# A change to a kernel

A Trainium2 kernel in Tile for eight cores. Each change is traced through the code before it is run; then its result is given, and at the end why.

## The inputs

From the reference program:

~~~python
D_MODEL = 1024
BATCH = 1
SEQ = 512
DEPTH = 1
D_RNN = 1024
RNN_BLOCKS = 4
RNN_BW = D_RNN // RNN_BLOCKS
CONV_W = 4
LRU_C = 8.0
ATT_GROUPS = ((128, 1), (512, 4), (2048, 16))
N_GROUPS = len(ATT_GROUPS)
ATT_HEADS = 8
ATT_HEAD_DIM = 64
ATT_W = ATT_HEADS * ATT_HEAD_DIM
ATT_BLOCK = 128
OFF_XR = 0
OFF_YR = OFF_XR + D_RNN
OFF_Q = OFF_YR + D_RNN
OFF_K = OFF_Q + N_GROUPS * ATT_W
OFF_V = OFF_K + N_GROUPS * ATT_W
OFF_GA = OFF_V + N_GROUPS * ATT_W
OFF_GB = OFF_GA + D_MODEL
N_IN = OFF_GB + D_MODEL
N_EXPERTS = 32
TOP_K = 4
D_FF = D_MODEL
SWIGLU_ALPHA = 1.702
SWIGLU_LIMIT = 7.0
MOE_BLOCK = 128
PLE_DIM = 256
ALPHA = (2.0 * DEPTH) ** 0.25
BETA = (8.0 * DEPTH) ** -0.25
LN_EPS = 1e-5
kernel_name = 'hybrid_rglru_dilated_attn_moe_deepnorm'
_first_inputs = setup_float32
_narrow_inputs = setup_float32
~~~

## The kernel

This version passes the check below. Parts that the changes do not touch are left out, as marked.

~~~python
from contextlib import ExitStack
import numpy as np
import ml_dtypes
import concourse.bass as bass
from concourse import mybir
BF = mybir.dt.bfloat16
I32 = mybir.dt.int32
F32 = mybir.dt.float32
ACT = mybir.ActivationFunctionType
ALU = mybir.AluOpType
AX = mybir.AxisListType
ALPHA = 2.0 ** 0.25
EPS = 1e-5
GROUPS = [list(range(8))]
NEG = -1.0e30
OFF_YR, OFF_Q, OFF_K, OFF_V, OFF_GA, OFF_GB = 1024, 2048, 3584, 5120, 6656, 7680
WBUFS = 16
INFLIGHT = 4
NWARM = 10
CAP = 128
ALL = ("core_a", "core_b", "hbm")
def input_shard_spec():
# ... lines 23 to 37 left out
def _constants():
# ... lines 39 to 43 left out
    cols["iota"] = np.tile(i[None, :], (128, 1))
# ... lines 45 to 53 left out
def kernel(tc, ins, outs):
# ... lines 55 to 62 left out
    with ExitStack() as es:
        cp = es.enter_context(tc.tile_pool(name="cp", bufs=1))
        wp = es.enter_context(tc.tile_pool(name="wp", bufs=WBUFS))
        ex = es.enter_context(tc.tile_pool(name="ex", bufs=1))
        mix = tc.tile_pool(name="mix", bufs=1)
        mx = mix.__enter__()
        ps = tc.tile_pool(name="ps", bufs=4, space=bass.MemoryType.PSUM)
        pp = ps.__enter__()
        def c(name):
            o, n = offs[name]
            return consts[:, o:o + n]
        def f2k(name):
            return mx.tile([128, 512], F32, name=name, tag="f2k", bufs=6)
        def mmt():
            return pp.tile([128, 512], F32, name="mm")
        def tpt():
            return pp.tile([128, 1024], BF, name="tp", tag="mm")
        consts = cp.tile([128, pos], BF, name="consts")
        ident = consts[:, 0:128]
        xs = [mx.tile([128, 1024], BF, name=f"xs{r}", tag="f2k", bufs=6) for r in range(4)]
        x_v = ins["x"][0].rearrange("(i r) d -> i r d", r=4)
        w_in = ins["w_in"][0]
        def load_cols(dst, off, n, eng):
            eng.dma_start(out=dst, in_=w_in[:, bass.ds(off, n)].rearrange("(k p) c -> p k c", p=128))
        vrow = ex.tile([128, 128], BF, name="vrow")
        warm = mx.tile([128, 512], BF, name="warm", tag="f2k", bufs=6)
        nc.vector.memset(warm[:], 0.0)
        vrow2 = mx.tile([128, 128], BF, name="vrow2")
# ... lines 91 to 101 left out
        wxr = mx.tile([128, 8, 256], BF, name="wxr")
        wq01 = mx.tile([128, 8, 128], BF, name="wq01", tag="wz", bufs=3)
        wk01 = mx.tile([128, 8, 128], BF, name="wk01", tag="wz", bufs=3)
        wyr = mx.tile([128, 8, 128], BF, name="wyr", tag="wz", bufs=3)
        wqk2 = mx.tile([128, 8, 128], BF, name="wqk2")
        wv = mx.tile([128, 8, 192], BF, name="wv")
        wga = mx.tile([128, 8, 128], BF, name="wga")
        wgb = mx.tile([128, 8, 128], BF, name="wgb")
        wrg = mx.tile([128, 2, 128], BF, name="wrg")
        wig = mx.tile([128, 2, 128], BF, name="wig")
# ... lines 112 to 129 left out
        def piece(dst, src):
            d = nc.sync.dma_start(out=dst, in_=src)
            if len(flight) >= INFLIGHT:
                tc.add_manual_dep(d.ins, flight[-INFLIGHT].ins.name,
                                  mybir.DependencyInfo(mybir.DependencyClass.Sync, mybir.DependencyReason.DATA),
                                  reason="bulk loads in flight")
            flight.append(d)
        def half(src, q):
            w = wp.tile([128, 8, 512], BF, name="w")
            v = src[:, q * 512:(q + 1) * 512].rearrange("(k p) n -> p k n", p=128)
            for k in range(0, 8, 2):
                piece(w[:, k:k + 2, :], v[:, k:k + 2, :])
            return w
        def big(src):
            return [half(src, q) for q in range(2)]
        def cols_of(w, k, j):
            return w[j // 4][:, k, (j % 4) * 128:(j % 4 + 1) * 128]
        w_rnn = big(ins["w_rnn_out"][0])
        w_att = wp.tile([128, 4, 1024], BF, name="w")
# ... lines 149 to 151 left out
        xr = mx.tile([128, 2, 515], BF, name="xr")
        k0 = mx.tile([128, 512], BF, name="k0")
        k1 = mx.tile([128, 512], BF, name="k1")
# ... lines 155 to 157 left out
        m0 = mx.tile([128, 4, 512], BF, name="m0")
        m1 = mx.tile([128, 128], BF, name="m1")
        nc.gpsimd.memset(m0[:], 0.0)
        nc.gpsimd.memset(m1[:], 0.0)
        fill = nc.gpsimd.to_reg(NEG)
        for r in range(4):
            mv_ = m0[:, r, :].rearrange("p (r j) -> p r j", r=4)
            nc.gpsimd.affine_select(mv_, mv_, [[-1, 4], [-4, 128]], ALU.is_ge, fill, base=r, channel_multiplier=4)
            nc.gpsimd.affine_select(mv_, mv_, [[1, 4], [4, 128]], ALU.is_ge, fill, base=128 - r, channel_multiplier=-4)
        nc.gpsimd.affine_select(m1[:], m1[:], [[-1, 128]], ALU.is_ge, fill, base=0, channel_multiplier=1)
        def own_tokens(dst, src, eng):
            for q in range(2):
                eng.dma_start(out=dst[q * 64:(q + 1) * 64, :], in_=src[:, q * 512:(q + 1) * 512])
        x_own = mx.tile([128, 512], BF, name="x_own")
        own_tokens(x_own, ins["x"][0, bass.ds(pid * 64, 64), :], nc.gpsimd)
        def vec_rows(pool, nm):
            tl = pool.tile([128, 512], BF, name=nm)
            own_tokens(tl, ins[nm][:, :].to_broadcast([64, 1024]), nc.gpsimd)
            return tl
        ln1 = (vec_rows(mx, "ln1_g"), vec_rows(mx, "ln1_b"))
        wr = ex.tile([128, 8, 32], BF, name="wr")
        nc.gpsimd.dma_start(out=wr[:], in_=ins["w_router"][0].rearrange("(k p) e -> p k e", p=128))
        br = ex.tile([1, 32], BF, name="br")
        nc.gpsimd.dma_start(out=br[:], in_=ins["b_router"][:, :])
        mhalf = ex.tile([128, 1], F32, name="mhalf")
        nc.vector.memset(mhalf[:], -0.5)
        quarter = mx.tile([128, 1], F32, name="quarter")
        nc.vector.memset(quarter[:], 0.25)
        ew = [[], [], [], []]
        def load_gate_up(e):
            g_, u_ = ins["w_gate"][0, e], ins["w_up"][0, e]
            g0, u0 = half(g_, 0), half(u_, 0)
            ew[e] += [[g0, half(g_, 1)], [u0, half(u_, 1)]]
        load_gate_up(0)
        load_gate_up(1)
        ew[0].append(big(ins["w_down"][0, 0]))
        vec = mx.tile([128, 13], F32, name="vec")
        sm = mx.tile([128, 8], F32, name="sm")
        diag = mx.tile([128, 8, 128], BF, name="diag")
        xT = mx.tile([128, 8, 512], BF, name="xT")
        xc = mx.tile([128, 2, 512], BF, name="xc")
        qA = mx.tile([128, 512], BF, name="qA")
        qC = mx.tile([64, 512], BF, name="qC")
        k2 = mx.tile([64, 512], BF, name="k2")
        vv = mx.tile([128, 4, 192], BF, name="vv")
        sg = mx.tile([128, 2, 512], BF, name="sg")
        hp = mx.tile([128, 512], BF, name="hp")
        oT = mx.tile([64, 512], BF, name="oT")
        oT_v = oT[:].rearrange("p (i r) -> p r i", r=4)
        def dil(tl, r):
            return tl.rearrange("p (i r) -> p r i", r=4)[:, r, :]
        def zmm(out, wt):
            for k in range(8):
                nc.tensor.matmul(out, lhsT=wt[:, k, :], rhs=xT[:, k, :], start=(k == 0), stop=(k == 7))
        front = tc.manual_schedule(engines={mybir.EngineType.PE, mybir.EngineType.Pool})
        front.__enter__()
        pw = mmt()
        for i in range(NWARM):
            nc.tensor.matmul(pw[:], lhsT=warm[:, 0:128], rhs=warm[:], start=True, stop=True)
        for r in range(4):
            tp = tpt()
# ... lines 219 to 257 left out
        def scores(r):
            s = sc[r] = pp.tile([128, 1024], F32, name="s", bufs=2)
# ... lines 260 to 265 left out
            st = mx.tile([128, 4], F32, name="st", bufs=2)
            nc.vector.tensor_reduce(st[:, 0:1], s[:, 0:768], AX.X, ALU.max)
            nc.vector.tensor_scalar(st[:, 1:2], st[:, 0:1], -0.125, None, ALU.mult)
            pe = mx.tile([128, 768], BF, name="pe", tag="wz", bufs=3)
# ... lines 270 to 273 left out
        def probs_T(r):
            tp = tpt()
            for j in range(6):
                nc.tensor.transpose(tp[:, j * 128:(j + 1) * 128], sc[r][:, j * 128:(j + 1) * 128], ident)
            pt = mx.tile([128, 768], BF, name="pt", tag="wz", bufs=3)
            nc.scalar.copy(pt[:], tp[:, 0:768])
            sc[r] = pt
        def attend(r):
            po = mmt()
            for j in range(6):
                lv = vv[:, j, 0:64] if j < 4 else vv[:, r, (j - 3) * 64:(j - 2) * 64]
                nc.tensor.matmul(po[0:64, 0:128], lhsT=lv, rhs=sc[r][:, j * 128:(j + 1) * 128], start=(j == 0), stop=(j == 5))
            nc.vector.tensor_copy(oT_v[:, r, :], po[0:64, 0:128])
        def merge_gate(i, w):
            pz = mmt()
            zmm(pz[:], w)
            nc.scalar.activation(sg[:, i, :], pz[:], ACT.Tanh, scale=0.5)
            nc.vector.tensor_scalar(sg[:, i, :], sg[:, i, :], 0.5, 0.5, ALU.mult, ALU.add)
        def heat(t, n):
            for i in range(n):
                nc.tensor.matmul(t[:, 0:512], lhsT=ident, rhs=consts[:, 0:512], start=True, stop=True)
# ... lines 295 to 339 left out
        nc.vector.scalar_tensor_tensor(y2[:], y2[:], 1.0, yr[:], ALU.add, ALU.mult)
        nc.vector.scalar_tensor_tensor(hp[:], y2[:], 0.5, hh[:], ALU.mult, ALU.mult)
        merge_gate(1, wgb)
        attend(2)
        probs_T(3)
        ht = pp.tile([128, 1024], F32, name="s", bufs=2)
        heat(ht, 3)
        attend(3)
        g_all = mx.tile([128, 2, 8, 64], BF, name="g_all")
        h_all = mx.tile([128, 8, 64], BF, name="h_all")
        o_all = mx.tile([128, 4, 64], BF, name="o_all")
        with tc.collective(replica_groups=GROUPS, shared_outs=[g_all[:], h_all[:], o_all[:]], sems=4) as cc:
            a2a = "R p (S t) -> S p R t"
            i2 = cc.remote_dma_broadcast_einops(h_all[:], hp[:], remote_sem=cc.sems[2], rearrange=a2a)
            i0 = cc.remote_dma_broadcast_einops(g_all[:, 0], sg[:, 0, :], remote_sem=cc.sems[0], rearrange=a2a)
            i1 = cc.remote_dma_broadcast_einops(g_all[:, 1], sg[:, 1, :], remote_sem=cc.sems[1], rearrange=a2a)
            i3 = cc.remote_dma_broadcast_einops(o_all[:], oT[:], remote_sem=cc.sems[3],
                                                rearrange="R (b a) (S t) -> S (R a) b t", sizes={"a": 16})
            cc.wait_inc(cc.sems[0], i0, acquire=[g_all[:, 0]])
            cc.wait_inc(cc.sems[1], i1, acquire=[g_all[:, 1]])
            cc.wait_inc(cc.sems[2], i2, acquire=[h_all[:]])
            cc.wait_inc(cc.sems[3], i3, acquire=[o_all[:]])
        ya = mmt()
        for j in range(8):
            for k in range(8):
                nc.tensor.matmul(ya[:, j * 64:(j + 1) * 64], lhsT=cols_of(w_rnn, k, j), rhs=h_all[:, k, :],
                                 start=(k == 0), stop=(k == 7))
        t1 = f2k("t1")
        t2 = f2k("t2")
        nc.vector.tensor_mul(t1[:], ya[:], g_all[:, 0].rearrange("p r t -> p (r t)"))
        heat(ht, 10)
        yb = mmt()
        for j in range(8):
            for k in range(4):
                nc.tensor.matmul(yb[:, j * 64:(j + 1) * 64], lhsT=w_att[:, k, j * 128:(j + 1) * 128], rhs=o_all[:, k, :],
                                 start=(k == 0), stop=(k == 3))
        heat(ht, 5)
        mg = mx.tile([128, 8, 64], BF, name="mg")
        for h in range(2):
# ... lines 379 to 381 left out
        pair = ex.tile([128, 128], F32, name="pair")
        nc.vector.tensor_copy(pair[:], c("pair"))
        def by_halves(out, lhs_of, w, n=8, first=True):
            for k in range(n):
                for q in range(2):
                    nc.tensor.matmul(out[q * 64:(q + 1) * 64, :], lhsT=lhs_of(k), rhs=w(k, q),
                                     start=(first and k == 0), stop=(k == n - 1))
        def layer_norm(pool, pq, res, gb, outs_):
            bs = ex.tile([128, 6], F32, name="bs", bufs=2)
            nc.vector.bn_stats(bs[:], res[:])
            mv = ex.tile([128, 8], F32, name="mv", bufs=2)
            nc.vector.bn_aggr(mv[:, 0:2], bs[:])
            nc.vector.tensor_scalar(mv[:, 1:2], mv[:, 1:2], EPS, None, ALU.add)
            nc.tensor.matmul(pq[:, 0:2], lhsT=pair[:], rhs=mv[:, 0:2], start=True, stop=True)
            nc.vector.tensor_copy(mv[:, 2:4], pq[:, 0:2])
            nc.vector.tensor_sub(mv[:, 4:5], mv[:, 0:1], mv[:, 2:3])
            nc.vector.scalar_tensor_tensor(mv[:, 5:6], mv[:, 4:5], mv[:, 4:5], mv[:, 3:4], ALU.mult, ALU.add)
            nc.gpsimd.tensor_tensor(mv[:, 6:7], mv[:, 5:6], mhalf[:], ALU.pow)
            nc.vector.scalar_tensor_tensor(res[:], res[:], mv[:, 2:3], gb[0][:], ALU.subtract, ALU.mult)
            for o in outs_:
                nc.vector.scalar_tensor_tensor(o[:], res[:], mv[:, 6:7], gb[1][:], ALU.mult, ALU.add)
        r1 = ex.tile([128, 512], F32, name="res", bufs=2)
        ph = mmt()
        by_halves(ph, lambda k: mg[:, k, :], lambda k, q: w_out[q][:, k, :])
        nc.vector.scalar_tensor_tensor(r1[:], x_own[:], ALPHA, ph[:], ALU.mult, ALU.add)
        x1 = ex.tile([128, 512], F32, name="x1")
        x1h = ex.tile([128, 512], BF, name="x1h")
        layer_norm(pp, mmt(), r1, ln1, [x1h, x1])
        ps.__exit__(None, None, None)
        mix.__exit__(None, None, None)
        mo = es.enter_context(tc.tile_pool(name="mo", bufs=1, reuse_waits="tile"))
        ps2 = tc.tile_pool(name="ps2", bufs=4, space=bass.MemoryType.PSUM, reuse_waits="tile")
        pp = ps2.__enter__()
        banks = [pp.tile([128, 512], F32, name=f"mm{i}", tag=f"mm{i}", bufs=1) for i in range(4)]
        turn = [0]
        def mm2():
            turn[0] += 1
            return banks[turn[0] % 4]
        def tp2():
            return pp.tile([128, 1024], BF, name="tp", bufs=2)
        for z in banks:
            nc.scalar.mul(z[:], consts[:, 0:512], 0.0)
        x_all = mo.tile([128, 8, 512], BF, name="x_all", tag="land")
        x1l = mo.tile([128, 512], BF, name="x1l")
        nc.vector.tensor_sub(x1l[:], x1[:], x1h[:])
        G = mo.tile([64, 32], BF, name="G")
        G_all = mo.tile([128, 4, 32], BF, name="G_all")
        ccx = tc.collective(replica_groups=GROUPS, shared_outs=[x_all[:], G_all[:]], sems=2)
        cc = ccx.__enter__()
        ix = cc.remote_dma_broadcast_einops(x_all[:], x1h[:], remote_sem=cc.sems[0],
                                            repeat="R (c a) f -> S (R a) c f", sizes={"a": 16})
        xhT = mo.tile([128, 2, 512], BF, name="xhT")
        for i, xx in enumerate((x1h, x1l)):
            tp = tp2()
            for j in range(4):
                nc.tensor.transpose(tp[:, j * 128:(j + 1) * 128], xx[:, j * 128:(j + 1) * 128], ident)
            (nc.vector.tensor_copy if i else nc.scalar.copy)(xhT[:, i, :], tp[:, 0:512])
        pl = mm2()
        nc.tensor.matmul(pl[0:64, 0:32], lhsT=c("ones")[0:1, 0:64], rhs=br[:], start=True, stop=False)
        for i in range(2):
            for j in range(4):
                for q in range(2):
                    nc.tensor.matmul(pl[0:64, 0:32], lhsT=xhT[:, i, j * 128 + q * 64:j * 128 + (q + 1) * 64],
                                     rhs=wr[:, q * 4 + j, :], start=False, stop=(i == 1 and j == 3 and q == 1))
        lg = mo.tile([64, 32], F32, name="lg")
        nc.vector.tensor_copy(lg[:], pl[0:64, 0:32])
        top = mo.tile([64, 8], F32, name="top")
        nc.vector.max(top[:], lg[:])
        msk = mo.tile([64, 32], F32, name="msk")
        nc.vector.tensor_scalar(msk[:], lg[:], top[:, 3:4], None, ALU.is_ge)
        rs = mo.tile([64, 4], F32, name="rs")
        nc.vector.tensor_scalar(rs[:, 0:1], top[:, 0:1], -1.0, None, ALU.mult)
        nc.scalar.activation(lg[:], lg[:], ACT.Exp, bias=rs[:, 0:1])
        nc.vector.tensor_mul(lg[:], lg[:], msk[:])
        nc.vector.tensor_reduce(rs[:, 1:2], lg[:], AX.X, ALU.add)
        nc.vector.reciprocal(rs[:, 2:3], rs[:, 1:2])
        g_made = nc.vector.tensor_scalar(G[:], lg[:], rs[:, 2:3], None, ALU.mult)
        ig = cc.remote_dma_broadcast_einops(G_all[:], G[:], remote_sem=cc.sems[1],
                                            repeat="R (b a) f -> S (R a) b f", sizes={"a": 16})
        at = len(flight)
        load_gate_up(2)
        tc.add_manual_dep(flight[at].ins, g_made.ins.name,
                          mybir.DependencyInfo(mybir.DependencyClass.Sync, mybir.DependencyReason.DATA),
                          reason="gates first")
        ew[1].append(big(ins["w_down"][0, 1]))
        load_gate_up(3)
        ew[2].append(big(ins["w_down"][0, 2]))
        ew[3].append(big(ins["w_down"][0, 3]))
        wple = wp.tile([128, 2, 1024], BF, name="w")
        piece(wple[:], ins["w_ple"][0].rearrange("(k p) n -> p k n", p=128))
        wpg = big(ins["w_ple_gate"][0])
        ln2 = (vec_rows(mo, "ln2_g"), vec_rows(mo, "ln2_b"))
        ln3 = (vec_rows(mo, "ln3_g"), vec_rows(mo, "ln3_b"))
        bd = mo.tile([32, 1024], BF, name="bd")
        nc.gpsimd.dma_start(out=bd[:], in_=ins["b_down"][0])
        bpg = mo.tile([1, 1024], BF, name="bpg")
        nc.gpsimd.dma_start(out=bpg[:], in_=ins["b_ple_gate"][:, :])
        p_own = mo.tile([64, 256], BF, name="p_own")
        nc.gpsimd.dma_start(out=p_own[:], in_=ins["p"][0, 0])
        cc.wait_inc(cc.sems[0], ix, acquire=[x_all[:]])
        cc.wait_inc(cc.sems[1], ig, acquire=[G_all[:]])
        ccx.__exit__(None, None, None)
        GT = mo.tile([32, 64], BF, name="GT")
        tp = tp2()
        nc.tensor.transpose(tp[0:32, 0:64], G[:], ident[0:64, 0:64])
        nc.vector.tensor_copy(GT[:], tp[0:32, 0:64])
        ht = pp.tile([128, 512], F32, name="py", bufs=2)
        heat(ht, 9)
        Gl = mo.tile([128, 4, 4], F32, name="Gl")
        nc.vector.tensor_copy(Gl[:], G_all[:, :, bass.ds(pid * 4, 4)])
        mk = mo.tile([128, 4, 4], BF, name="mk")
        nc.vector.tensor_scalar(mk[:], Gl[:], 0.0, None, ALU.is_gt)
        pc = mm2()
        for b in range(4):
            for b2 in range(b):
                nc.tensor.matmul(pc[:, b * 4:(b + 1) * 4], lhsT=c("ones"), rhs=mk[:, b2, :], start=(b2 == 0), stop=False)
            nc.tensor.matmul(pc[:, b * 4:(b + 1) * 4], lhsT=c("tri"), rhs=mk[:, b, :], start=(b == 0), stop=True)
        for b in range(4):
            nc.tensor.matmul(pc[:, 16:20], lhsT=c("ones"), rhs=mk[:, b, :], start=(b == 0), stop=(b == 3))
        tg = mo.tile([128, 4, 4], F32, name="tg")
        nc.vector.scalar_tensor_tensor(tg[:].rearrange("p b e -> p (b e)"), pc[:, 0:16], 1.0,
                                       mk[:].rearrange("p b e -> p (b e)"), ALU.add, ALU.mult)
        nc.vector.tensor_scalar(tg[:], tg[:], -1.0, None, ALU.add)
        cnt = mo.tile([1, 4], I32, name="cnt")
        nc.vector.tensor_scalar(cnt[:], pc[0:1, 16:20], 1.0, float(CAP), ALU.max, ALU.min)
        full = mo.tile([1, 6], I32, name="full")
        nc.vector.tensor_copy(full[:, 0:4], pc[0:1, 16:20])
        iota = c("iota")
        tgo = mo.tile([128, 4], F32, name="tgo")
        Gh = mo.tile([128, 4, 4], F32, name="Gh")
        nc.vector.tensor_scalar(Gh[:], Gl[:], 0.5, None, ALU.mult)
        def dyn_mm(e, out, lhsT, rhs, start, stop, wide=0):
            srs, move = width[e]
            m = nc.tensor.matmul(out.shape_from_register(srs[0]), lhsT=lhsT, rhs=rhs.shape_from_register(srs[wide]),
                                 start=start, stop=stop)
            tc.add_manual_dep(m.ins, move.ins.name,
                              mybir.DependencyInfo(mybir.DependencyClass.NoSync, mybir.DependencyReason.SCHED_ONLY),
                              reason="shape register")
        def static_mm(e, out, lhsT, rhs, start, stop):
            nc.tensor.matmul(out, lhsT=lhsT, rhs=rhs, start=start, stop=stop)
        def slots(e):
            s0 = mo.tile([128, 4, 128], BF, name="Sel", bufs=2)
            s1 = mo.tile([128, 4, 128], BF, name="SelG", bufs=2)
            if CAP < 128:
                nc.vector.memset(s0[:], 0.0)
                nc.vector.memset(s1[:], 0.0)
            for b in range(4):
                nc.vector.tensor_scalar(s0[:, b, 0:CAP], iota[:, 0:CAP], tg[:, b, e:e + 1], None, ALU.is_equal)
            for b in range(4):
                nc.vector.tensor_scalar(s1[:, b, 0:CAP], iota[:, 0:CAP], tg[:, b, e:e + 1], Gh[:, b, e:e + 1], ALU.is_equal, ALU.mult)
            return s0, s1
        def gather(e, s0, mm_):
            xg = mo.tile([128, 8, 128], BF, name="xg", bufs=2)
            for q in range(2):
                pg = mm2()
                for k4 in range(4):
                    for b in range(4):
                        mm_(e, pg[:, k4 * 128:(k4 + 1) * 128], x_all[:, q * 4 + b, k4 * 128:(k4 + 1) * 128], s0[:, b, :],
                            b == 0, b == 3)
                (nc.vector.tensor_copy if q else nc.scalar.copy)(xg[:, q * 4:(q + 1) * 4, :].rearrange("p k s -> p (k s)"), pg[:])
            return xg
        def swiglu(pg, pu, hT, q):
            gb = mo.tile([128, 512], BF, name="gb", bufs=2)
            ub = mo.tile([128, 512], BF, name="ub", bufs=2)
            tt = mo.tile([128, 512], BF, name="tt", bufs=2)
            nc.vector.tensor_scalar(gb[:], pg[:], 7.0, None, ALU.min)
            nc.scalar.activation(tt[:], gb[:], ACT.Tanh, scale=0.851)
            nc.vector.tensor_scalar(ub[:], pu[:], -7.0, 7.0, ALU.max, ALU.min)
            nc.vector.scalar_tensor_tensor(tt[:], tt[:], 1.0, gb[:], ALU.add, ALU.mult)
            nc.vector.scalar_tensor_tensor(hT[:, q * 4:(q + 1) * 4, :].rearrange("p j s -> p (j s)"), ub[:], 1.0, tt[:],
                                           ALU.add, ALU.mult)
        def gate_up(e, xg):
            hT = mo.tile([128, 8, 128], BF, name="hT", bufs=2)
            for q in range(2):
                pg, pu = mm2(), mm2()
                for (pt_, w, vo) in ((pg, ew[e][0][q], 0), (pu, ew[e][1][q], 32)):
                    for j4 in range(4):
                        j = q * 4 + j4
                        js = slice(j4 * 128, (j4 + 1) * 128)
                        for k in range(8):
                            dyn_mm(e, pt_[:, js], w[:, k, js], xg[:, k, :], k == 0, False)
                        r = vo + e * 8 + j
                        dyn_mm(e, pt_[:, js], vrow[:], ident[:, r:r + 1].to_broadcast([128, 128]), False, True, wide=1)
                swiglu(pg, pu, hT, q)
            return hT
        def down(e, hT):
            ys = mo.tile([128, 1024], BF, name="ys", bufs=4)
            for q in range(2):
                down_half(ew[e][2], hT, ys, q)
            return ys
        def down_half(wd, hT, ys, q):
            py = pp.tile([128, 512], F32, name="py", bufs=2)
            for j in range(8):
                nc.tensor.matmul(py[:], lhsT=hT[:, j, :], rhs=wd[q][:, j, :], start=(j == 0), stop=(j == 7))
            (nc.vector.tensor_copy if q else nc.scalar.copy)(ys[:, q * 512:(q + 1) * 512], py[:])
        def gates_T(s1):
            g = mo.tile([128, 4, 128], BF, name="GTe", bufs=4)
            tp = tp2()
            for b in range(4):
                nc.tensor.transpose(tp[:, b * 128:(b + 1) * 128], s1[:, b, :], ident)
            nc.vector.tensor_copy(g[:].rearrange("p b t -> p (b t)"), tp[:, 0:512])
            return g
        part = mo.tile([128, 4, 1024], BF, name="part")
        s0, s1 = slots(0)
        xg = gather(0, s0, static_mm)
        width = []
        for e in range(4):
            n = nc.tensor.value_load(cnt[0:1, e:e + 1], min_val=1, max_val=CAP)
            srs = [nc.tensor.shape_register(2 * e + i) for i in range(2)]
            width.append((srs, nc.tensor.move_shape(srs, [[(1, n)], [(0, n)]])))
        mka = mo.tile([128, 4, 32], BF, name="mka")
        nc.vector.tensor_scalar(mka[:], G_all[:], 0.0, None, ALU.is_gt)
        pa = mm2()
        for b in range(4):
            nc.tensor.matmul(pa[:, 0:32], lhsT=c("ones"), rhs=mka[:, b, :], start=(b == 0), stop=(b == 3))
        nc.vector.tensor_reduce(full[:, 4:5], pa[0:1, 0:32], AX.X, ALU.max)
        fullest = nc.values_load(full[0:1, 4:5], min_val=0, max_val=512)
        ys, GTe, hT = [], [], []
        def overflow(e, blk, ov):
            f_hT, f_ys, f_gt = hT[3], y3, GTe[0]
            wg, wu, wd = ew[3][0], ew[3][1], ew[2][2]
            nc.vector.tensor_scalar(tgo[:], tg[:, :, e], float(-CAP * blk), None, ALU.add)
            for b in range(4):
                nc.vector.tensor_scalar(s0[:, b, 0:CAP], iota[:, 0:CAP], tgo[:, b:b + 1], None, ALU.is_equal)
                nc.vector.tensor_scalar(s1[:, b, 0:CAP], iota[:, 0:CAP], tgo[:, b:b + 1], Gh[:, b, e:e + 1], ALU.is_equal, ALU.mult)
            for q in range(2):
                pg = mm2()
                for k4 in range(4):
                    for b in range(4):
                        nc.tensor.matmul(pg[:, k4 * 128:(k4 + 1) * 128], lhsT=x_all[:, q * 4 + b, k4 * 128:(k4 + 1) * 128],
                                         rhs=s0[:, b, :], start=(b == 0), stop=(b == 3))
                nc.scalar.copy(xg[:, q * 4:(q + 1) * 4, :].rearrange("p k s -> p (k s)"), pg[:])
            for q in range(2):
                pg, pu = mm2(), mm2()
                for pt_, w, vo in ((pg, wg[q], 0), (pu, wu[q], 32)):
                    for j4 in range(4):
                        js = slice(j4 * 128, (j4 + 1) * 128)
                        r = vo + e * 8 + q * 4 + j4
                        for k in range(8):
                            nc.tensor.matmul(pt_[:, js], lhsT=w[:, k, js], rhs=xg[:, k, :], start=(k == 0), stop=False)
                        nc.tensor.matmul(pt_[:, js], lhsT=vrow[:], rhs=ident[:, r:r + 1].to_broadcast([128, 128]),
                                         start=False, stop=True)
                swiglu(pg, pu, f_hT, q)
            for b in range(4):
                tp = tp2()
                nc.tensor.transpose(tp[:, 0:128], s1[:, b, :], ident)
                nc.vector.tensor_copy(f_gt[:, b, :], tp[:, 0:128])
            for q in range(2):
                down_half(wd, f_hT, f_ys, q)
                for b in range(4):
                    po = mm2()
                    nc.tensor.matmul(po[:], lhsT=f_gt[:, b, :], rhs=f_ys[:, q * 512:(q + 1) * 512], start=True, stop=True)
                    sl = slice(q * 512, (q + 1) * 512)
                    nc.vector.tensor_add(ov[:, b, sl], po[:], ov[:, b, sl])
        def overflow_all():
            counts = [nc.values_load(full[0:1, e:e + 1], min_val=0, max_val=512) for e in range(4)]
            ov, got = (t[:].rearrange("p k n -> p (k n)").rearrange("p (b n) -> p b n", b=4) for t in ew[3][2])
            nc.vector.memset(ov, 0.0)
            for e in range(4):
                with tc.If(counts[e] > CAP):
                    for w, src in ((ew[3][0], "w_gate"), (ew[3][1], "w_up"), (ew[2][2], "w_down")):
                        for q in range(2):
                            v = ins[src][0, e][:, q * 512:(q + 1) * 512].rearrange("(k p) n -> p k n", p=128)
                            nc.sync.dma_start(out=w[q][:], in_=v)
                    overflow(e, 1, ov)
                    for blk in range(2, -(-512 // CAP)):
                        with tc.If(counts[e] > CAP * blk):
                            overflow(e, blk, ov)
            with tc.collective(replica_groups=GROUPS, shared_outs=[got], sems=1) as cc:
                inc = cc.remote_dma_broadcast_einops(got, ov, remote_sem=cc.sems[0], rearrange="R (S a) b f -> S (R a) b f")
                cc.wait_inc(cc.sems[0], inc, acquire=[got])
            po = mm2()
            for q in range(2):
                for b in range(4):
                    nc.tensor.matmul(po[q * 64:(q + 1) * 64, :], lhsT=c("sel")[:, b * 64:(b + 1) * 64],
                                     rhs=got[:, b, q * 512:(q + 1) * 512], start=(b == 0), stop=(b == 3))
            nc.vector.scalar_tensor_tensor(x1[:], po[:], 1.0 / ALPHA, x1[:], ALU.mult, ALU.add)
        def combine_first():
            for q in range(2):
                for b in range(4):
                    po = mm2()
                    for i in range(3):
                        nc.tensor.matmul(po[:], lhsT=GTe[i][:, b, :], rhs=ys[i][:, q * 512:(q + 1) * 512],
                                         start=(i == 0), stop=(i == 2))
                    (nc.vector.tensor_copy if b % 2 else nc.scalar.copy)(part[:, b, q * 512:(q + 1) * 512], po[:])
        for e in range(4):
            hT.append(gate_up(e, xg))
            GTe.append(gates_T(s1))
            if e < 3:
                s0, s1 = slots(e + 1)
                xg = gather(e + 1, s0, dyn_mm)
            if e > 0:
                ys.append(down(e - 1, hT[e - 1]))
        pT = mo.tile([128, 2, 64], BF, name="pT")
        tp = tp2()
        for k in range(2):
            nc.tensor.transpose(tp[:, k * 64:(k + 1) * 64], p_own[:, k * 128:(k + 1) * 128], ident[0:64, 0:64])
        nc.vector.tensor_copy(pT[:].rearrange("p k t -> p (k t)"), tp[:, 0:128])
        front.__exit__(None, None, None)
        front = tc.manual_schedule(engines={mybir.EngineType.PE, mybir.EngineType.Pool, mybir.EngineType.Activation,
                                            mybir.EngineType.DVE})
        front.__enter__()
        y3 = mo.tile([128, 1024], BF, name="ys", bufs=4)
        down_half(ew[3][2], hT[3], y3, 0)
        combine_first()
        p_all = wp.tile([128, 4, 1024], BF, name="w")
        with tc.collective(replica_groups=GROUPS, shared_outs=[p_all[:]], sems=2) as cc:
            incs = []
            for q in range(2):
                sl = slice(q * 512, (q + 1) * 512)
                if q:
                    down_half(ew[3][2], hT[3], y3, 1)
                for b in range(4):
                    po = mm2()
                    nc.tensor.matmul(po[:], lhsT=GTe[3][:, b, :], rhs=y3[:, sl], start=True, stop=(b % 2 == 1))
                    if b % 2:
                        nc.vector.tensor_add(part[:, b, sl], po[:], part[:, b, sl])
                    else:
                        nc.tensor.matmul(po[:], lhsT=ident, rhs=part[:, b, sl], start=False, stop=True)
                        nc.scalar.copy(part[:, b, sl], po[:])
                incs.append(cc.remote_dma_broadcast_einops(p_all[:, :, sl], part[:, :, sl], remote_sem=cc.sems[q],
                                                           rearrange="R (S a) b f -> S (R a) b f"))
            for q in range(2):
                cc.wait_inc(cc.sems[q], incs[q], acquire=[p_all[:, :, q * 512:(q + 1) * 512]])
        ple = mo.tile([128, 512], F32, name="ple")
        pq = mm2()
        by_halves(pq, lambda k: pT[:, k, :], lambda k, q: wple[:, k, q * 512:(q + 1) * 512], n=2)
        nc.vector.tensor_scalar(ple[:], pq[:], 0.5, None, ALU.mult)
        with tc.If(fullest > CAP):
            overflow_all()
        r2 = ex.tile([128, 512], F32, name="res", bufs=2)
        ph = mm2()
        for q in range(2):
            nc.tensor.matmul(ph[q * 64:(q + 1) * 64, :], lhsT=GT[:], rhs=bd[:, q * 512:(q + 1) * 512], start=True, stop=False)
        for q in range(2):
            for b in range(4):
                nc.tensor.matmul(ph[q * 64:(q + 1) * 64, :], lhsT=c("sel")[:, b * 64:(b + 1) * 64],
                                 rhs=p_all[:, b, q * 512:(q + 1) * 512], start=False, stop=(b == 3))
        nc.vector.scalar_tensor_tensor(r2[:], x1[:], ALPHA, ph[:], ALU.mult, ALU.add)
        x2 = mo.tile([128, 512], F32, name="x2")
        x2h = mo.tile([128, 512], BF, name="x2h")
        layer_norm(pp, mm2(), r2, ln2, [x2h, x2])
        x2T = mo.tile([128, 4, 128], BF, name="x2T")
        tp = tp2()
        for j in range(4):
            nc.tensor.transpose(tp[:, j * 128:(j + 1) * 128], x2h[:, j * 128:(j + 1) * 128], ident)
        nc.vector.tensor_copy(x2T[:].rearrange("p k t -> p (k t)"), tp[:, 0:512])
        r3 = ex.tile([128, 512], F32, name="res", bufs=2)
        ph = mm2()
        for q in range(2):
            nc.tensor.matmul(ph[q * 64:(q + 1) * 64, :], lhsT=c("ones")[0:1, 0:64], rhs=bpg[:, q * 512:(q + 1) * 512],
                             start=True, stop=False)
        by_halves(ph, lambda k: x2T[:, k % 4, (k // 4) * 64:(k // 4 + 1) * 64], lambda k, q: wpg[q][:, k, :], first=False)
        tt = mo.tile([128, 512], F32, name="tg3")
        nc.scalar.activation(tt[:], ph[:], ACT.Tanh, scale=0.5)
        nc.vector.scalar_tensor_tensor(tt[:], tt[:], 1.0, ple[:], ALU.add, ALU.mult)
        nc.vector.scalar_tensor_tensor(r3[:], x2[:], ALPHA, tt[:], ALU.mult, ALU.add)
        xo = mo.tile([128, 512], BF, name="xo")
        layer_norm(pp, mm2(), r3, ln3, [xo])
        every = mo.tile([128, 8, 512], BF, name="every", tag="land")
        with tc.collective(replica_groups=GROUPS, shared_outs=[every[:]], sems=1) as cc:
            inc = cc.remote_dma_broadcast_einops(every[:], xo[:], remote_sem=cc.sems[0],
                                                 repeat="R (c a) f -> S (R a) c f", sizes={"a": 16})
            cc.wait_inc(cc.sems[0], inc, acquire=[every[:]])
        o_v = outs[0][0].rearrange("(r b a) d -> b r a d", r=8, b=4)
        for b in range(4):
            for q in range(2):
                (nc.sync if b % 2 else nc.scalar).dma_start(out=o_v[b][:, :, q * 512:(q + 1) * 512], in_=every[:, q * 4 + b, :])
        front.__exit__(None, None, None)
        ps2.__exit__(None, None, None)
~~~

## The check

Each version is built for the chip and then run in the instruction-level simulator with its race detector on. The run must end, and the outputs must be finite and agree with the reference within bounds. A version can fail by a data race, a semaphore race, a deadlock, NaN or inf, wrong values, a read of memory that it has not written, or a refusal by the build. The simulator fills memory that was never written with NaN and refuses most reads of bytes that still belong to an earlier tile. Tile gives a tile its slot at its first write; tiles of one tag take their slots in the order in which the code first writes them, while other ready work may be reordered; a deadlock over slots is found when the kernel is built. The race detector takes semaphore waits and drains, with what follows from them, as order. Queue order serves between TensorE's matmuls and transposes, except in the row-tile case below; on another engine it does not order a compute instruction's write after an earlier compute instruction's read, whatever the distance. It also counts as data races, when nothing orders them, two engines on one PSUM bank and 32-partition quadrant, reads included; two matmuls from different row tiles of one tiling mode into one bank and quadrant; and two Pool instructions in which different Q7 cores both read or both write the same 16 partitions, the cores being counted from each operand's start partition. A wait on an engine's compute instruction covers its earlier compute instructions. Most reads of SBUF or PSUM bytes last written under another tensor's name are refused, padding included.

## Change 1, to the kernel above

~~~diff
--- before.py
+++ after.py
@@ -170,9 +170,9 @@
                 eng.dma_start(out=dst[q * 64:(q + 1) * 64, :], in_=src[:, q * 512:(q + 1) * 512])
         x_own = mx.tile([128, 512], BF, name="x_own")
         own_tokens(x_own, ins["x"][0, bass.ds(pid * 64, 64), :], nc.gpsimd)
-        def vec_rows(pool, nm):
+        def vec_rows(pool, nm, eng=nc.gpsimd):
             tl = pool.tile([128, 512], BF, name=nm)
-            own_tokens(tl, ins[nm][:, :].to_broadcast([64, 1024]), nc.gpsimd)
+            own_tokens(tl, ins[nm][:, :].to_broadcast([64, 1024]), eng)
             return tl
         ln1 = (vec_rows(mx, "ln1_g"), vec_rows(mx, "ln1_b"))
         wr = ex.tile([128, 8, 32], BF, name="wr")
@@ -181,6 +181,9 @@
         nc.gpsimd.dma_start(out=br[:], in_=ins["b_router"][:, :])
         mhalf = ex.tile([128, 1], F32, name="mhalf")
         nc.vector.memset(mhalf[:], -0.5)
+        eps_row = ex.tile([128, 2], F32, name="eps_row")
+        nc.vector.memset(eps_row[:, 0:1], 0.0)
+        nc.vector.memset(eps_row[:, 1:2], EPS)
         quarter = mx.tile([128, 1], F32, name="quarter")
         nc.vector.memset(quarter[:], 0.25)
         ew = [[], [], [], []]
@@ -194,7 +197,7 @@
         vec = mx.tile([128, 13], F32, name="vec")
         sm = mx.tile([128, 8], F32, name="sm")
         diag = mx.tile([128, 8, 128], BF, name="diag")
-        xT = mx.tile([128, 8, 512], BF, name="xT")
+        xT = ex.tile([128, 8, 512], BF, name="xT", tag="land")
         xc = mx.tile([128, 2, 512], BF, name="xc")
         qA = mx.tile([128, 512], BF, name="qA")
         qC = mx.tile([64, 512], BF, name="qC")
@@ -359,6 +362,10 @@
             cc.wait_inc(cc.sems[1], i1, acquire=[g_all[:, 1]])
             cc.wait_inc(cc.sems[2], i2, acquire=[h_all[:]])
             cc.wait_inc(cc.sems[3], i3, acquire=[o_all[:]])
+        x_all = ex.tile([128, 8, 512], BF, name="x_all", tag="land")
+        G_all = ex.tile([128, 4, 32], BF, name="G_all")
+        ccx = tc.collective(replica_groups=GROUPS, shared_outs=[x_all[:], G_all[:]], sems=2)
+        cc = ccx.__enter__()
         ya = mmt()
         for j in range(8):
             for k in range(8):
@@ -387,16 +394,16 @@
                     nc.tensor.matmul(out[q * 64:(q + 1) * 64, :], lhsT=lhs_of(k), rhs=w(k, q),
                                      start=(first and k == 0), stop=(k == n - 1))
         def layer_norm(pool, pq, res, gb, outs_):
+            nc.tensor.matmul(pq[:, 0:2], lhsT=pair[:], rhs=eps_row[:], start=True, stop=False)
             bs = ex.tile([128, 6], F32, name="bs", bufs=2)
             nc.vector.bn_stats(bs[:], res[:])
             mv = ex.tile([128, 8], F32, name="mv", bufs=2)
             nc.vector.bn_aggr(mv[:, 0:2], bs[:])
-            nc.vector.tensor_scalar(mv[:, 1:2], mv[:, 1:2], EPS, None, ALU.add)
-            nc.tensor.matmul(pq[:, 0:2], lhsT=pair[:], rhs=mv[:, 0:2], start=True, stop=True)
-            nc.vector.tensor_copy(mv[:, 2:4], pq[:, 0:2])
-            nc.vector.tensor_sub(mv[:, 4:5], mv[:, 0:1], mv[:, 2:3])
-            nc.vector.scalar_tensor_tensor(mv[:, 5:6], mv[:, 4:5], mv[:, 4:5], mv[:, 3:4], ALU.mult, ALU.add)
+            nc.tensor.matmul(pq[:, 0:2], lhsT=pair[:], rhs=mv[:, 0:2], start=False, stop=True)
+            nc.vector.tensor_sub(mv[:, 4:5], mv[:, 0:1], pq[:, 0:1])
+            nc.vector.scalar_tensor_tensor(mv[:, 5:6], mv[:, 4:5], mv[:, 4:5], pq[:, 1:2], ALU.mult, ALU.add)
             nc.gpsimd.tensor_tensor(mv[:, 6:7], mv[:, 5:6], mhalf[:], ALU.pow)
+            nc.vector.tensor_copy(mv[:, 2:3], pq[:, 0:1])
             nc.vector.scalar_tensor_tensor(res[:], res[:], mv[:, 2:3], gb[0][:], ALU.subtract, ALU.mult)
             for o in outs_:
                 nc.vector.scalar_tensor_tensor(o[:], res[:], mv[:, 6:7], gb[1][:], ALU.mult, ALU.add)
@@ -421,13 +428,9 @@
             return pp.tile([128, 1024], BF, name="tp", bufs=2)
         for z in banks:
             nc.scalar.mul(z[:], consts[:, 0:512], 0.0)
-        x_all = mo.tile([128, 8, 512], BF, name="x_all", tag="land")
-        x1l = mo.tile([128, 512], BF, name="x1l")
+        x1l = mo.tile([128, 512], BF, name="x1l", tag="x1l")
         nc.vector.tensor_sub(x1l[:], x1[:], x1h[:])
         G = mo.tile([64, 32], BF, name="G")
-        G_all = mo.tile([128, 4, 32], BF, name="G_all")
-        ccx = tc.collective(replica_groups=GROUPS, shared_outs=[x_all[:], G_all[:]], sems=2)
-        cc = ccx.__enter__()
         ix = cc.remote_dma_broadcast_einops(x_all[:], x1h[:], remote_sem=cc.sems[0],
                                             repeat="R (c a) f -> S (R a) c f", sizes={"a": 16})
         xhT = mo.tile([128, 2, 512], BF, name="xhT")
@@ -467,17 +470,17 @@
         load_gate_up(3)
         ew[2].append(big(ins["w_down"][0, 2]))
         ew[3].append(big(ins["w_down"][0, 3]))
+        ln2 = (vec_rows(mo, "ln2_g", nc.sync), vec_rows(mo, "ln2_b", nc.sync))
+        ln3 = (vec_rows(mo, "ln3_g", nc.sync), vec_rows(mo, "ln3_b", nc.sync))
+        bd = mo.tile([32, 1024], BF, name="bd")
+        nc.sync.dma_start(out=bd[:], in_=ins["b_down"][0])
+        bpg = mo.tile([1, 1024], BF, name="bpg")
+        nc.sync.dma_start(out=bpg[:], in_=ins["b_ple_gate"][:, :])
+        p_own = mo.tile([64, 256], BF, name="p_own")
+        nc.sync.dma_start(out=p_own[:], in_=ins["p"][0, 0])
         wple = wp.tile([128, 2, 1024], BF, name="w")
         piece(wple[:], ins["w_ple"][0].rearrange("(k p) n -> p k n", p=128))
         wpg = big(ins["w_ple_gate"][0])
-        ln2 = (vec_rows(mo, "ln2_g"), vec_rows(mo, "ln2_b"))
-        ln3 = (vec_rows(mo, "ln3_g"), vec_rows(mo, "ln3_b"))
-        bd = mo.tile([32, 1024], BF, name="bd")
-        nc.gpsimd.dma_start(out=bd[:], in_=ins["b_down"][0])
-        bpg = mo.tile([1, 1024], BF, name="bpg")
-        nc.gpsimd.dma_start(out=bpg[:], in_=ins["b_ple_gate"][:, :])
-        p_own = mo.tile([64, 256], BF, name="p_own")
-        nc.gpsimd.dma_start(out=p_own[:], in_=ins["p"][0, 0])
         cc.wait_inc(cc.sems[0], ix, acquire=[x_all[:]])
         cc.wait_inc(cc.sems[1], ig, acquire=[G_all[:]])
         ccx.__exit__(None, None, None)
@@ -531,7 +534,7 @@
                 nc.vector.tensor_scalar(s1[:, b, 0:CAP], iota[:, 0:CAP], tg[:, b, e:e + 1], Gh[:, b, e:e + 1], ALU.is_equal, ALU.mult)
             return s0, s1
         def gather(e, s0, mm_):
-            xg = mo.tile([128, 8, 128], BF, name="xg", bufs=2)
+            xg = mo.tile([128, 8, 128], BF, name="xg", bufs=3)
             for q in range(2):
                 pg = mm2()
                 for k4 in range(4):
@@ -583,22 +586,23 @@
             return g
         part = mo.tile([128, 4, 1024], BF, name="part")
         s0, s1 = slots(0)
-        xg = gather(0, s0, static_mm)
+        xgs = [gather(0, s0, static_mm)]
         width = []
         for e in range(4):
             n = nc.tensor.value_load(cnt[0:1, e:e + 1], min_val=1, max_val=CAP)
             srs = [nc.tensor.shape_register(2 * e + i) for i in range(2)]
             width.append((srs, nc.tensor.move_shape(srs, [[(1, n)], [(0, n)]])))
-        mka = mo.tile([128, 4, 32], BF, name="mka")
-        nc.vector.tensor_scalar(mka[:], G_all[:], 0.0, None, ALU.is_gt)
-        pa = mm2()
-        for b in range(4):
-            nc.tensor.matmul(pa[:, 0:32], lhsT=c("ones"), rhs=mka[:, b, :], start=(b == 0), stop=(b == 3))
-        nc.vector.tensor_reduce(full[:, 4:5], pa[0:1, 0:32], AX.X, ALU.max)
-        fullest = nc.values_load(full[0:1, 4:5], min_val=0, max_val=512)
         ys, GTe, hT = [], [], []
+        def fullest_expert():
+            mka = mo.tile([128, 4, 32], BF, name="mka")
+            nc.vector.tensor_scalar(mka[:], G_all[:], 0.0, None, ALU.is_gt)
+            pa = mm2()
+            for b in range(4):
+                nc.tensor.matmul(pa[:, 0:32], lhsT=c("ones"), rhs=mka[:, b, :], start=(b == 0), stop=(b == 3))
+            nc.vector.tensor_reduce(full[:, 4:5], pa[0:1, 0:32], AX.X, ALU.max)
+            return nc.values_load(full[0:1, 4:5], min_val=0, max_val=512)
         def overflow(e, blk, ov):
-            f_hT, f_ys, f_gt = hT[3], y3, GTe[0]
+            xg, f_hT, f_ys, f_gt = xgs[3], hT[3], y3, GTe[0]
             wg, wu, wd = ew[3][0], ew[3][1], ew[2][2]
             nc.vector.tensor_scalar(tgo[:], tg[:, :, e], float(-CAP * blk), None, ALU.add)
             for b in range(4):
@@ -665,11 +669,14 @@
                                          start=(i == 0), stop=(i == 2))
                     (nc.vector.tensor_copy if b % 2 else nc.scalar.copy)(part[:, b, q * 512:(q + 1) * 512], po[:])
         for e in range(4):
-            hT.append(gate_up(e, xg))
-            GTe.append(gates_T(s1))
-            if e < 3:
-                s0, s1 = slots(e + 1)
-                xg = gather(e + 1, s0, dyn_mm)
+            hT.append(gate_up(e, xgs[e]))
+            for e2 in ((1, 2), (3,), (), ())[e]:
+                GTe.append(gates_T(s1))
+                s0, s1 = slots(e2)
+                xgs.append(gather(e2, s0, dyn_mm))
+            if e == 1:
+                GTe.append(gates_T(s1))
+                fullest = fullest_expert()
             if e > 0:
                 ys.append(down(e - 1, hT[e - 1]))
         pT = mo.tile([128, 2, 64], BF, name="pT")
@@ -682,15 +689,14 @@
                                             mybir.EngineType.DVE})
         front.__enter__()
         y3 = mo.tile([128, 1024], BF, name="ys", bufs=4)
-        down_half(ew[3][2], hT[3], y3, 0)
         combine_first()
+        for q in range(2):
+            down_half(ew[3][2], hT[3], y3, q)
         p_all = wp.tile([128, 4, 1024], BF, name="w")
         with tc.collective(replica_groups=GROUPS, shared_outs=[p_all[:]], sems=2) as cc:
             incs = []
             for q in range(2):
                 sl = slice(q * 512, (q + 1) * 512)
-                if q:
-                    down_half(ew[3][2], hT[3], y3, 1)
                 for b in range(4):
                     po = mm2()
                     nc.tensor.matmul(po[:], lhsT=GTe[3][:, b, :], rhs=y3[:, sl], start=True, stop=(b % 2 == 1))
@@ -707,20 +713,29 @@
         pq = mm2()
         by_halves(pq, lambda k: pT[:, k, :], lambda k, q: wple[:, k, q * 512:(q + 1) * 512], n=2)
         nc.vector.tensor_scalar(ple[:], pq[:], 0.5, None, ALU.mult)
+        ht = pp.tile([128, 512], F32, name="py", bufs=2)
+        heat(ht, 8)
         with tc.If(fullest > CAP):
             overflow_all()
+        ht = pp.tile([128, 512], F32, name="py", bufs=2)
+        every = wp.tile([128, 8, 512], BF, name="w")
+        ccx = tc.collective(replica_groups=GROUPS, shared_outs=[every[:]], sems=1)
+        cc = ccx.__enter__()
         r2 = ex.tile([128, 512], F32, name="res", bufs=2)
         ph = mm2()
         for q in range(2):
             nc.tensor.matmul(ph[q * 64:(q + 1) * 64, :], lhsT=GT[:], rhs=bd[:, q * 512:(q + 1) * 512], start=True, stop=False)
         for q in range(2):
+            heat(ht, 4)
             for b in range(4):
                 nc.tensor.matmul(ph[q * 64:(q + 1) * 64, :], lhsT=c("sel")[:, b * 64:(b + 1) * 64],
                                  rhs=p_all[:, b, q * 512:(q + 1) * 512], start=False, stop=(b == 3))
+        heat(ht, 5)
         nc.vector.scalar_tensor_tensor(r2[:], x1[:], ALPHA, ph[:], ALU.mult, ALU.add)
         x2 = mo.tile([128, 512], F32, name="x2")
         x2h = mo.tile([128, 512], BF, name="x2h")
         layer_norm(pp, mm2(), r2, ln2, [x2h, x2])
+        heat(ht, 8)
         x2T = mo.tile([128, 4, 128], BF, name="x2T")
         tp = tp2()
         for j in range(4):
@@ -736,13 +751,12 @@
         nc.scalar.activation(tt[:], ph[:], ACT.Tanh, scale=0.5)
         nc.vector.scalar_tensor_tensor(tt[:], tt[:], 1.0, ple[:], ALU.add, ALU.mult)
         nc.vector.scalar_tensor_tensor(r3[:], x2[:], ALPHA, tt[:], ALU.mult, ALU.add)
-        xo = mo.tile([128, 512], BF, name="xo")
+        xo = mo.tile([128, 512], BF, name="xo", tag="x1l")
         layer_norm(pp, mm2(), r3, ln3, [xo])
-        every = mo.tile([128, 8, 512], BF, name="every", tag="land")
-        with tc.collective(replica_groups=GROUPS, shared_outs=[every[:]], sems=1) as cc:
-            inc = cc.remote_dma_broadcast_einops(every[:], xo[:], remote_sem=cc.sems[0],
-                                                 repeat="R (c a) f -> S (R a) c f", sizes={"a": 16})
-            cc.wait_inc(cc.sems[0], inc, acquire=[every[:]])
+        inc = cc.remote_dma_broadcast_einops(every[:], xo[:], remote_sem=cc.sems[0],
+                                             repeat="R (c a) f -> S (R a) c f", sizes={"a": 16})
+        cc.wait_inc(cc.sems[0], inc, acquire=[every[:]])
+        ccx.__exit__(None, None, None)
         o_v = outs[0][0].rearrange("(r b a) d -> b r a d", r=8, b=4)
         for b in range(4):
             for q in range(2):
~~~

### Trace

1. Hunks in order.
 - `vec_rows` gains `eng`.
 - `eps_row` [128,2] F32 goes in `ex`, with two memsets.
 - `xT` moves from `mx` to `ex`, tag "land".
 - `x_all` (tag "land") and `G_all` move to `ex`, and their collective opens before `ya`.
 - `layer_norm`: EPS enters through an extra matmul, and DVE reads `pq` directly.
 - `x1l` gets tag "x1l".
 - ln2, ln3, `bd`, `bpg` and `p_own` load on `nc.sync`, before `wple`.
 - `xg` bufs 2→3, with a list `xgs`.
 - `fullest_expert()` becomes a function called at e==1.
 - The expert loop is reordered.
 - `combine_first` precedes both halves of `down_half` for `y3`.
 - Heats are added; `every` moves to `wp`, tag "w", and its collective opens after the If.
 - `xo` shares tag "x1l".

2. `vec_rows` and the moved loads. `ln1` keeps the default gpsimd. Can SP carry the moved loads? They are plain copies with no transpose or accumulate. The Trainium skill says that a cast during DMA needs the GpSimd path, so source and destination dtypes must agree. `piece` already moves `w_gate`, `w_ple` and `w_ple_gate` on `nc.sync` into BF tiles, so those inputs are bf16. The dtype of `ln2_g`, `b_down`, `b_ple_gate` and `p` is not printed; no printed line shows a float32 input. Left open.

3. Order on SP. The moved loads target `mo` tiles written nowhere else. They are not in `flight`, so `flight[-INFLIGHT]` for `wple` still names a bulk piece. They may queue behind pieces that wait for slots. Counting `wp` tiles (`w_rnn` 1-2, `w_att` 3; `w_out` is in a left-out line, taken as 4-5): ew[0] 6-9, ew[1] 10-13, wd0 14-15, ew[2] 16-19, wd1 20-21, ew[3] 22-25, wd2 26-27, wd3 28-29, `wple` 30, `wpg` 31-32. Tile 29 needs tile 13 freed by `gate_up(1)`, which needs none of the moved loads. `p_own` is first read after the loop, and `ln2` and `bd` later still. No cycle.

4. `eps_row`. Both columns are written by memsets, 0.0 and EPS, before any matmul reads them. `ex` outlives `mix`, and all three calls of `layer_norm` can read it.

5. `layer_norm` numbers. Old: `pair`ᵀ·[mean, var+EPS]. New: `pair`ᵀ·[0, EPS] with start=True, then `pair`ᵀ·[mean, var] with start=False. These are equal by linearity whatever `pair` holds. Could the group be broken between its two matmuls? Only another start, or a bf16 transpose, in the same bank would clear the bits. PE order is manual, and no PE instruction stands between the two; both use K=128, so one row tile. Closed.

6. DVE operands. `tensor_sub(mv[:, 4:5], mv[:, 0:1], pq[:, 0:1])` has one PSUM input. `scalar_tensor_tensor(mv[:, 5:6], mv[:, 4:5], mv[:, 4:5], pq[:, 1:2], ...)` has in0 and the pointer scalar in SBUF and in1 in PSUM. The Trainium skill allows at most one tensor input from PSUM, with pointer scalars not counted. Pool's `pow` reads `mv[:, 5:6]` and `mhalf`, both SBUF. `mv[:, 2:3]` is copied from `pq` before the centring reads it. `mv[:, 3:4]` is now unwritten; does anything read it? The old reader was replaced by `pq[:, 1:2]`, so no. DVE writes column 2 while Pool writes column 6: disjoint bytes.

7. "land" in `ex`. `xT` and `x_all` are both [128,8,512] BF, one slot. Could a peer write `x_all` while local PE still reads `xT`? The printed readers, `zmm` and `merge_gate`, all precede the first collective. `x_all` is named in `shared_outs` at entry, so its slot needs `xT` released before peers may write. A printed read of `xT` after the entry could make a cycle; there is none, and `ya`, `yb` read `h_all`, `o_all`. Lines 379-381 are left out and produce `mg`. Closed on the printed lines.

8. The collective held open over `ps.__exit__` and `mix.__exit__`. Its landing tiles are in `ex`, which stays. Send sources `x1h` (`ex`) and `G` (`mo`) are written before their sends. The only Pool compute between entry and first send is `pow`, which waits on DVE, not on a peer. All cores reach the entry in the same order. The first collective's four waits are done before, and a send needs peers' entry, so an early core cannot satisfy an old wait through data sends.

9. Space. The first phase moves 8 KiB from `mx` to `ex` and adds `G_all` at 256 B and `eps_row` at 8 B, 32 padded. The total cannot be formed, since tiles and `pos` lie in left-out lines; the printed part is roughly 206 KiB and growth is 288 B. This remains a small risk. In the second phase `mo` drops the 8 KiB "land" and gains 2 KiB of `xg`.

10. Expert loop by hand.
 - Before: `slots(0)`, `xgs[0]`.
 - e=0: `gate_up(0)`; e2=1: GTe0 from s1(0), slots(1), xgs[1]; e2=2: GTe1 from s1(1), slots(2) reusing slots(0)'s buffers, read already by `gather(0)` and `gates_T`; xgs[2] takes the third slot.
 - e=1: `gate_up(1)`; e2=3: GTe2, slots(3), xgs[3] into xgs[0]'s slot, whose reader `gate_up(0)` is earlier on PE; then GTe3, `fullest`, `down(0)`.
 - e=2: `gate_up(2)` writes hT2 into hT0's slot, freed by `down(0)`; `down(1)`. e=3: `gate_up(3)`, `down(2)`.

 GTe has four tiles on bufs=4 and `ys` 3+1 on 4. Each `GTe[i]` matches expert i.

11. Dynamic widths. `gather(2, ..., dyn_mm)` uses `width[2]`, filled before the loop for all four. Columns past the count keep old bank data; are they written at all? `nc.scalar.mul(z[:], consts[:, 0:512], 0.0)` fills every bank, and the four bank tiles are never released. Stale columns are finite and meet zero rows of GTe.

12. `fullest_expert`. `G_all` was acquired before `GT`. `pa` takes a turn of `mm2`, finished by its DVE reduce. `full[:, 4:5]` is written before `values_load`. `fullest` is assigned at e==1, before the If. The overflow branch binds `xgs[3]`, the newest `xg`, which nothing replaces; `s0`, `s1` are expert 3's.

13. `y3`. `combine_first` reads only `ys[0..2]` and `GTe[0..2]`, all issued earlier. Both halves of `y3` then precede the p_all loop that reads `y3[:, sl]`. `part` is written in `combine_first` before its adds.

14. Heats. "py" has two banks, "tp" two, `mm0..3` four: eight in total. Heat writes a py bank inside the open `ph` groups; does its start=True clear `ph`'s bits? The zero region is the output's own 2 KiB bank, and `ph` is another. No engine reads `ht`. The slot was last read by the ACT or DVE copies of `down_half`, whose release the new tile waits for.

15. `every` and `xo`. `p_all` is w tile 33 and `every` 34; by count they follow tiles 17 and 18, of ew[2], last read by `gate_up(2)`. `wpg` stays live among at most 12 of 16. The If, with its own collective, closes before `every`'s opens, so none nest. `xo` is wholly written by the last `layer_norm`; `x1l`'s last reader, the PE transposes, is far earlier.

16. Weighing. No certain fault was found. The riskiest new access is the peers' write of `x_all` over `xT`'s bytes, closed by `shared_outs=[x_all[:], G_all[:]]` standing after the last printed `xT` read. Open are the unprinted input dtypes and the first phase's 288 B of extra space, both build refusals if bad. The forecast is a pass.

Verdict before the run: it passes the check (chance of passing: 77 in 100).

### Result

The version passed the check.

## Why change 1 passed

A near version deadlocked:

~~~text
concourse.bass_interp.DeadlockException: Deadlock detected!
Tile py_2408 (needed by I-2128, BassTileConditionalBlock from kernel.py::718) is waiting for a slot of tag 'py' (without tag= or offset=, a tile's tag is its name) of pool 'ps2' (bufs=2); only 1 of that tag's slots is held (by py_2119), but this control-flow block can't start until as many are free as its body uses.
If the tiles on a line above must be live at the same time, raise bufs= for their tag or give some of them another tag.
Core 0, ins I-5248, InstRemoteDMABroadcastHostgenTriggerAnt from kernel.py::722 deadlocked waiting for instruction I-2128, BassTileConditionalBlock from kernel.py::718 to start in instruction I-5248
[cut]
~~~

From that version to this one:

~~~diff
--- before.py
+++ after.py
@@ -718,4 +718,5 @@
         with tc.If(fullest > CAP):
             overflow_all()
+        ht = pp.tile([128, 512], F32, name="py", bufs=2)
         every = wp.tile([128, 8, 512], BF, name="w")
         ccx = tc.collective(replica_groups=GROUPS, shared_outs=[every[:]], sems=1)
~~~

The easiest place to break is the `py` tag around `with tc.If(fullest > CAP):`. The change adds `heat(ht, 8)` before the If and `heat(ht, 4)`, `heat(ht, 5)` and `heat(ht, 8)` after it. `overflow_all` runs `down_half`, which takes `py` tiles, and the tag has `bufs=2`. The near version has no `ht = pp.tile([128, 512], F32, name="py", bufs=2)` after the If, so the later heats write the tile that the first heat made. That tile stays live across the branch and holds one of the two slots.

The message states the rule: the control-flow block "can't start until as many are free as its body uses". It reports one slot held, by `py_2119` (likely the pre-If `ht`), while `py_2408` in the body waits. The block never starts, and a trigger of the collective opened after the If waits for it: line 722 of the near version is `cc = ccx.__enter__()`, by the numbering of the second diff.

With the added line, the first `ht` has its last access in `heat(ht, 8)` before the If, so it is released. The later heats use a new tile that takes its slot at its first write, after the block. Both slots are then free when the block starts.

On a chip. No chip run of this version is shown, and a pass in the simulator leaves that open.

The trace in hindsight. The forecast was right, but no step closed the deciding risk. Step 14 asked about banks and `has_written` bits and closed on "The slot was last read by the ACT or DVE copies of `down_half`, whose release the new tile waits for." That is true of the first `ht`. For the second, made after the If, the printed code does not show whether the tile before it in its slot is the first `ht`, which nothing reads, or a `py` tile of `down_half`. The step never counted `py` slots across the If. Step 16 chose "The riskiest new access is the peers' write of `x_all` over `xT`'s bytes"; that access made no fault, and the near run shows a risk that no step weighed, a `py` tile held across the If.

The result settles the doubts of steps 2 and 9 for the build: dtypes and space were accepted. Steps 3, 7 and 9 leaned on left-out lines.

To carry over. When a change uses a tile on both sides of a Tile `If`, count its tag's slots: as the message puts it, the block can't start until as many are free as its body uses. If a tile held across the block leaves too few, make a fresh tile after the block, or give the held tile another tag.
